# A change to a kernel

A Trainium2 kernel in raw Bass. Each change is traced through the code before it is run; then its result is given, and at the end why.

## The inputs

From the reference program:

~~~python
D_MODEL = 1024
BATCH = 1
SEQ = 256
DEPTH = 1
DEC_BATCH = 8
DEC_SEQ = 8
PAST_LEN = 2048
PAGE_SIZE = 128
D_MIX = D_MODEL
CONV_W = D_MIX // 2
CONV_GROUPS = 8
CONV_K = 3
LRU_W = D_MIX - CONV_W
LRU_HEADS = 8
LRU_HEAD_DIM = LRU_W // LRU_HEADS
LRU_CONV_K = 4
LRU_C = 8.0
N_EXPERTS = 32
TOP_K = 4
D_FF = D_MODEL
SWIGLU_LIMIT = 7.0
SWIGLU_ALPHA = 1.702
MOE_BLOCK = 128
LN_EPS = 1e-5
RMS_EPS = 1e-6
DEEPNORM_ALPHA = (2.0 * DEPTH) ** 0.25
DEEPNORM_BETA = (8.0 * DEPTH) ** -0.25
IN_COLS = 3 * CONV_W + 2 * LRU_W
kernel_name = "hybrid_conv_rglru_moe_decoder_step"
~~~

The reference program's inputs, by name, type and shape:

~~~text
x_prompt: float32 [1, 256, 1024]
x_sample: float32 [8, 8, 1024]
state_conv_a: float32 [1, 8, 2, 512]
state_conv_b: float32 [1, 8, 3, 512]
state_lru_h: float32 [1, 8, 512]
w_in: float32 [1, 1024, 2560]
conv_a_w: float32 [1, 3, 512]
conv_b_w: float32 [1, 4, 512]
conv_b_b: float32 [1, 512]
lru_wa: float32 [1, 8, 64, 64]
lru_ba: float32 [1, 512]
lru_wi: float32 [1, 8, 64, 64]
lru_bi: float32 [1, 512]
lru_lambda: float32 [1, 512]
gn_a: float32 [1, 512]
gn_b: float32 [1, 512]
w_out: float32 [1, 1024, 1024]
ln1_g: float32 [1, 1024]
ln1_b: float32 [1, 1024]
router_w: float32 [1, 1024, 32]
router_b: float32 [1, 32]
exp_w_gate: float32 [1, 32, 1024, 1024]
exp_b_gate: float32 [1, 32, 1024]
exp_w_up: float32 [1, 32, 1024, 1024]
exp_b_up: float32 [1, 32, 1024]
exp_w_down: float32 [1, 32, 1024, 1024]
exp_b_down: float32 [1, 32, 1024]
ln2_g: float32 [1, 1024]
ln2_b: float32 [1, 1024]
~~~

## The kernel

This version passes the check below. Parts that the changes do not touch are left out, as marked.

~~~python
import math
from contextlib import ExitStack
import concourse.bass as bass
from concourse import mybir
P = 128
D = 1024
CH = D // P
SEQ = 256
NB, DS = 8, 8
T = SEQ + NB * DS
TILES = [(0, 128), (128, 128), (256, 64)]
CW = 512
# ... lines 13 to 18 left out
NE, TOPK = 32, 4
UT = 64
MAXU = NE + T * TOPK // UT
TABW = MAXU + 2
HALF = D // 2
SLOTW = 4 * D
NSLOT = 6
# ... lines 26 to 28 left out
BELOW, TAKEN = -3e38, 3e38
X1_SHARES = (1, 2, 1)
# ... lines 31 to 33 left out
ROW_SA, ROW_SB, ROW_H0, ROW_LG, ROW_LB, ROWS = 13, 29, 53, 61, 63, 65
CHAN = 68
OUT_PA, OUT_PB, OUT_PH, OUT_SA, OUT_SB, OUT_SH, OUTS = 0, 2, 5, 6, 22, 46, 54
# ... lines 37 to 50 stand in the diff
    ALU, ACT, AX = mybir.AluOpType, mybir.ActivationFunctionType, mybir.AxisListType
    with ExitStack() as ctx:
        def sb(name, shape, dt=fp32):
            return ctx.enter_context(nc.sbuf_tensor(name, shape, dt))
        def sem(name):
            return ctx.enter_context(nc.semaphore(name))
        ring = sb("ring", [P, NSLOT, SLOTW])
        late_pad = sb("late_pad", [P, SLOTW])
        x = late_pad[:, 0:3 * D].rearrange("p (t n) -> p t n", n=D)
        ln_g = late_pad[:, 3 * D:4 * D]
        xT = sb("xT", [P, CH, T])
        ident = sb("ident", [P, P])
        ones = sb("ones", [P, P])
# ... lines 64 to 68 left out
        member = sb("member", [P, 3, UT], bf16)
# ... lines 70 to 76 left out
        iota_e = sb("iota_e", [P, NE])
        unit_base = sb("unit_base", [P, TABW])
        unit_steps = sb("unit_steps", [P, T // UT - 1])
        iota_s = sb("iota_s", [P, UT])
        part_1 = sb("part_1", [P, 1])
        router_w = sb("router_w", [P, CH, NE])
        router_b = sb("router_b", [P, NE])
        ln_b = sb("ln_b", [P, D])
        stats = sb("stats", [P, 3, 12])
        mean_var = sb("mean_var", [P, 3, 2])
        rstd = sb("rstd", [P, 3])
        shift = sb("shift", [P, 3])
        unit_expert = sb("unit_expert", [1, TABW], i32)
        units_through = sb("units_through", [1, NE], i32)
        last_unit = sb("last_unit", [1, 1], i32)
        AREA = 4 * SLOTW
        area = sb("area", [P, AREA])
        at = [0]
        def carve(parts, *dims):
            n = math.prod(dims)
            v = area[0:parts, at[0]:at[0] + n]
            at[0] += n
            assert at[0] <= AREA, at[0]
            return v if len(dims) == 1 else v.rearrange("p (a b) -> p a b", b=dims[1])
# ... lines 101 to 105 left out
        mult = carve(P, CT, OW)
# ... lines 107 to 118 left out
        sq_sum = carve(P, 2, T)
        mixT = sb("mixT", [P, CH, T])
        rms = sb("rms", [P, 6])[:, :]
# ... lines 122 to 129 stand in the diff
        gates_T = ln_b[:, HALF + HALF // 2:HALF + HALF // 2 + P + UT]
        down_bias = ln_b[:, 0:HALF]
        y_least = ln_b[:, HALF:HALF + HALF // 2].bitcast(bf16)
# ... lines 133 to 139 stand in the diff
        gsum = carve(P, 6)
# ... lines 141 to 151 stand in the diff
        expert_col = carve(P, 1)
        first_place = carve(P, 3)
        gate_rest = carve(P, 3, NE)
# ... lines 155 to 160 left out
        x_parts = [xT_flat[:, k * HALF:(k + 1) * HALF].bitcast(bf16) for k in range(5)] + \
            [mixT_flat[:, k * HALF:(k + 1) * HALF].bitcast(bf16) for k in range(3)]
        x_rows = mixT_flat[:, 3 * HALF:4 * HALF]
        xTu = mixT_flat[:, 4 * HALF:5 * HALF]
# ... lines 165 to 170 stand in the diff
            "params_in gatew_in router_in ln1_in ln2_in "
            "ident_ok four_ok consts_ok pads_ok bd_zero hist_ok "
# ... lines 173 to 185 left out
        slot_loaded = [sem(f"slot_loaded{i}") for i in range(NSLOT)]
        pad_loaded = [sem(f"pad_loaded{i}") for i in range(NSLOT)]
        x_in, x1_ok, ln2_ok = ([sem(f"{n}{t}") for t in range(3)] for n in ("x_in", "x1_ok", "ln2_ok"))
        arrived = [sem(f"arrived{c}") for c in range(CH)]
        piece_in = {3: {0: arrived[0], 3: arrived[1]}, 5: {0: arrived[2], 3: arrived[3]}}
        half_used = [sem(f"half_used{m}") for m in range(3)]
# ... lines 192 to 197 left out
        def slot_src(s, e):
            m = experts[s // 2]
            rows = m[e, (s % 2) * HALF:(s % 2 + 1) * HALF, :] if isinstance(e, int) else \
# ... lines 201 to 209 stand in the diff
        def sample_cols(v_, j):
            w_ = v_[:, j, S0:OW]
            return bass.AP(tensor=w_.tensor, offset=w_.offset, ap=[w_.ap[0], (SEG, NB), (1, DS)])
        @block.sync
        def _(sp):
            for t, (t0, n) in enumerate(TILES):
                src = a["x_prompt"][0, t0:t0 + n, :] if t < 2 else a["x_sample"].rearrange("b s d -> (b s) d")
                sp.dma_start(x[0:n, t, :], src).then_inc(x_in[t], 16)
            for i, (g, s) in enumerate(IN_GROUPS[:3]):
                group = ring[:, s, :].rearrange("p (c n) -> p c n", n=CW)
                if i == 0:
                    for c in range(CH):
                        sp.dma_start(group[:, c, :], w_in_v[:, c, g * CW:(g + 1) * CW])\
                            .then_inc(arrived[c] if c < CH - 1 else slot_loaded[s], 16)
# ... lines 224 to 226 left out
                sp.dma_start(group, w_in_v[:, :, g * CW:(g + 1) * CW]).then_inc(slot_loaded[s], 16)
# ... lines 228 to 236 left out
            for s in range(3):
                sp.dma_start(ring[:, s, :], slot_src(s, 0)).then_inc(slot_loaded[s], 16)
# ... lines 239 to 245 left out
            for i, (g, s) in enumerate(IN_GROUPS[3:]):
                sp.wait_ge(S["proj_done"], CT * (i + 1))
                sp.dma_start(ring[:, s, :].rearrange("p (c n) -> p c n", n=CW),
                             w_in_v[:, :, g * CW:(g + 1) * CW]).then_inc(slot_loaded[s], 16)
            sp.wait_ge(S["proj_done"], 3 * CT)
            sp.dma_start(slot(5), w_out_v[:, CT:CH, :]).then_inc(slot_loaded[5], 16)
            sp.wait_ge(S["proj_done"], 4 * CT)
            sp.dma_start(slot(3), w_out_v[:, 0:CT, :]).then_inc(slot_loaded[3], 16)
            sp.wait_ge(S["proj_done"], 5 * CT)
# ... lines 255 to 264 stand in the diff
            sp.wait_ge(S["states_sb"], 1)
            for name, col, n in (("prompt_conv_a", OUT_PA, 2), ("prompt_conv_b", OUT_PB, 3),
# ... lines 267 to 269 left out
                dst = a[name][0]
                if "conv" in name:
                    dst = dst.rearrange("b k c -> (b k) c")
                sp.dma_start(dst, states_out[col:col + n, :]).then_inc(S["states_dma"], 16)
            for t in range(3):
                sp.wait_ge(x1_ok[t], X1_SHARES[t])
            for g in range(4):
# ... lines 277 to 302 stand in the diff
                if s not in piece_in:
                    sp.dma_start(ring[:, s, :], slot_src(s, NE - 1)).then_inc(slot_loaded[s], 16)
# ... lines 305 to 308 left out
            sp.wait_ge(slot_loaded[4], 16 * (NE - 1 + PRIOR[4]))
# ... lines 310 to 316 left out
            for s in piece_in:
                for piece in piece_in[s].values():
                    sp.wait_ge(piece, 32)
                sp.sem_inc(slot_loaded[s], 16)
            for t, (t0, n) in enumerate(TILES):
                for h_ in range(2):
                    cols = slice(h_ * HALF, (h_ + 1) * HALF)
                    sp.wait_ge(ln2_ok[t], h_ + 1 if t < 2 else 1)
                    dst = a["y_prompt"][0, t0:t0 + n, cols] if t < 2 else \
                        a["y_sample"].rearrange("b s d -> (b s) d")[:, cols]
                    src = result[:, t, cols] if t < 2 else result[UT * h_:UT * h_ + UT, 2, 0:HALF]
                    sp.dma_start(dst, src).then_inc(S["out_dma"], 16)
# ... lines 329 to 331 left out
        def _(pool):
            g = nc.gpsimd
            step = [0]
            def settle(ins):
                step[0] += 1
                ins.then_inc(S["pool_step"], 1)
                pool.wait_ge(S["pool_step"], step[0])
# ... lines 339 to 387 left out
            for j in range(CT):
                last = put_samples(j, OUT_SA, 2, cv_pad[:, j, samples], SEG - 2)
# ... lines 390 to 427 stand in the diff
                    cols = slice(h_ * HALF, (h_ + 1) * HALF)
                    pool.wait_ge(S["ln2_scaled"], 2 * t + h_ + 1)
                    g.tensor_tensor(result[:, t, cols], result[:, t, cols], ln2_b[:, cols], ALU.add)\
                        .then_inc(ln2_ok[t], 1)
        @block.scalar
        def _(act):
            s_ = nc.scalar
            step = [0]
            def settle(ins):
                step[0] += 1
                ins.then_inc(S["act_step"], 1)
                act.wait_ge(S["act_step"], step[0])
# ... lines 440 to 511 left out
            def states_copied():
                act.wait_ge(S["states_psum"], 1)
                s_.copy(states_out, bank[2][0:OUTS, :]).then_inc(S["states_sb"], 1)
# ... lines 515 to 519 left out
            def logit_parts(t):
                n = TILES[t][1]
                act.wait_ge(S["part_psum"], NORM_ORDER.index(t) + 1)
                s_.copy(logit_part[:, t, 0:n], bank[LOGIT_BANKS[t]][:, 0:n]).then_inc(S["part_ok"], 1)
            def root(t):
                n = TILES[t][1]
                act.wait_ge(S["var_ok"], NORM_ORDER.index(t) + 1)
                s_.activation(rstd[0:n, t:t + 1], rstd[0:n, t:t + 1], ACT.Sqrt).then_inc(S["rstd_ok"], 1)
            def normed(t):
                n = TILES[t][1]
                act.wait_ge(S["shift_ok"], NORM_ORDER.index(t) + 1)
                s_.activation(x[0:n, t, :], x[0:n, t, :], ACT.Identity, bias=shift[0:n, t:t + 1],
                              scale=rstd[0:n, t:t + 1]).then_inc(S["norm_ok"], 1)
# ... lines 533 to 541 left out
            x1t(1, 1, 4)
            root(1)
            logit_parts(2)
            logit_parts(1)
            normed(1)
# ... lines 547 to 562 stand in the diff
            act.wait_ge(S["rest_ok"], 3)
            s_.copy(x_parts[7][0:UT, :], rests[0][0:UT]).then_inc(S["mid_ok"], 1)
            s_.copy(x_parts[6][UT:P, :], rests[0][0:UT]).then_inc(S["mid_ok"], 1)
            act.wait_ge(S["banks_open"], 1)
            for t, (t0, n) in enumerate(TILES):
                for h_ in range(2):
                    s_.mul(sum_bank(t, h_), x[0:n, t, h_ * HALF:(h_ + 1) * HALF], ALPHA).then_inc(S["seeded"], 1)
# ... lines 570 to 577 left out
            act.wait_ge(S["tab_ok"], 1)
            n_last = act.value_load(last_unit[0:1, 0:1], min_val=NE - 1, max_val=MAXU - 1)
            def unit(u, more_to_come):
# ... lines 581 to 587 left out
                if more_to_come:
                    act.wait_ge(S["xu_psum"], u + 2)
                    s_.copy(xTu, bank[3][:, :]).then_inc(S["xu_ok"], 1)
# ... lines 591 to 604 left out
            for t in range(2):
# ... lines 606 to 608 left out
                for h_ in range(2):
                    cols = slice(h_ * HALF, (h_ + 1) * HALF)
# ... lines 611 to 616 left out
        def _(dve):
            v = nc.vector
            step = [0]
            def settle(ins):
                step[0] += 1
                ins.then_inc(S["dve_step"], 1)
                dve.wait_ge(S["dve_step"], step[0])
# ... lines 624 to 682 left out
            v.tensor_copy(bias_sel[:, :], four_ident[0:3 * NE, 0:1].to_broadcast([3 * NE, UT])).then_inc(S["sel_ok"], 1)
# ... lines 684 to 689 left out
            for dst, row in ((gained_w, ROW_LG), (shifted_w, ROW_LB)):
                for h_ in range(2):
                    part = slice(4 * h_, 4 * h_ + 4)
                    last = v.tensor_tensor(dst[:, part, :], router_w[:, part, :],
                                           chan[:, :, row + h_].unsqueeze(2).to_broadcast([P, 4, NE]), ALU.mult)
# ... lines 695 to 701 stand in the diff
                dve.wait_ge(S["proj_done"], 3 * CT + j + 1)
                v.tensor_tensor(cv_pad[:, j, HIST:S0], bank[j][:, 0:SEQ], gate_c[:, j, 0:SEQ], ALU.mult)\
# ... lines 704 to 710 left out
            v.scalar_tensor_tensor(mult, tmp, 1.0, mult, ALU.add, ALU.mult).then_inc(S["one_m"], 1)
# ... lines 712 to 722 left out
            v.tensor_tensor_scan(h, decay.rearrange("p c w -> p (c w)"), drive.rearrange("p c w -> p (c w)"),
                                 0.0, ALU.mult, ALU.add).then_inc(S["h_ok"], 1)
# ... lines 725 to 768 left out
            gated_a(1)
            dve.wait_ge(S["rmsb_psum"], 1)
# ... lines 771 to 778 stand in the diff
                n = TILES[t][1]
                for h_ in range(2):
                    src = banks[h_][0:n, :] if t < 2 else banks[h_][UT * h_:UT * h_ + UT, :]
# ... lines 782 to 798 left out
            def inverse_variance(t, n, s):
                settle(v.bn_aggr(mean_var[0:n, t, :], stats[0:n, t, :].rearrange("p (a b) -> p a b", b=6)))
                settle(v.tensor_scalar(rstd[0:n, t:t + 1], mean_var[0:n, t, 1:2], LN_EPS, None, ALU.add))
                v.reciprocal(rstd[0:n, t:t + 1], rstd[0:n, t:t + 1]).then_inc(S[s], 1)
# ... lines 803 to 813 stand in the diff
                v.scalar_tensor_tensor(dst[:, t, :], dst[:, t, :], rstd[:, t:t + 1], ln_b[:, :],
                                       ALU.mult, ALU.add).then_inc(x1_ok[t], 1)
            dve.wait_ge(S["ln1_in"], 32)
            def residual(t):
                n, i = TILES[t][1], NORM_ORDER.index(t)
                dve.wait_ge(S["out_psum"], i + 1)
# ... lines 820 to 823 left out
            def half_residual(t, h_, done):
                cols = slice(h_ * HALF, (h_ + 1) * HALF)
                dve.wait_ge(S["out_psum"], done)
                v.scalar_tensor_tensor(x[:, t, cols], bank[CONV_BANKS[t][h_]][:, :], rms[:, 3 + t:4 + t], x[:, t, cols],
                                       ALU.mult, ALU.add).then_inc(S["resid_ok"], 1)
                dve.wait_ge(S["resid_ok"], done)
                settle(v.bn_stats(stats[:, t, 6 * h_:6 * h_ + 6], x[:, t, cols]))
# ... lines 831 to 848 stand in the diff
            base_logits(2)
            dve.wait_ge(S["x1t_psum"], 1)
            affine(x, 0)
            half_residual(1, 1, 4)
            inverse_variance(1, P, "var_ok")
            best_experts(0)
# ... lines 855 to 883 stand in the diff
                              src[:, :, :].unsqueeze(2).to_broadcast([P, 3, 2, UT]))
# ... lines 885 to 891 stand in the diff
            settle(v.reduce_sum(gsum[:, 3:6], gate_of, AX.X))
            settle(v.reciprocal(gsum[:, 3:6], gsum[:, 3:6]))
            settle(v.tensor_tensor(gate_of, gate_of, gsum[:, 3:6].unsqueeze(2).to_broadcast([P, 3, NE]), ALU.mult))
# ... lines 895 to 899 left out
            dve.wait_ge(S["member_ok"], 1)
            gated_members(first_member, slice(0, 1))
            dve.wait_ge(S["tab_ok"], 1)
            dve.wait_ge(S["gathered"], 1)
            dve.wait_ge(S["gated_ok"], 1)
            for t in range(2):
                dve.wait_ge(S["hi_ok"], t + 1)
                v.tensor_tensor(rests[t], x[:, t, :], x_parts[3 * t], ALU.subtract).then_inc(S["rest_ok"], 1)
            dve.wait_ge(S["rest_ok"], 2)
            dve.wait_ge(S["mid_ok"], 1)
            v.tensor_tensor(x_parts[2], rests[0], x_parts[1], ALU.subtract).then_inc(S["parts_ok"], 1)
# ... lines 911 to 916 left out
            v.tensor_tensor(x_parts[5], rests[1], x_parts[4], ALU.subtract).then_inc(S["parts_ok"], 1)
# ... lines 918 to 921 left out
            n_last = dve.value_load(last_unit[0:1, 0:1], min_val=NE - 1, max_val=MAXU - 1)
            def unit(u, then=None):
                dve.wait_ge(S["gate_done"], u + 1)
                v.tensor_scalar(bank[0][:, :], bank[0][:, :], LIMIT, None, ALU.min).then_inc(S["gate_free"], 1)
# ... lines 926 to 932 stand in the diff
                v.tensor_scalar(bank[1][:, :], bank[1][:, :], LIMIT, -LIMIT, ALU.min, ALU.max)\
                    .then_inc(S["up_free"], 1)
                dve.wait_ge(S["up_free"], u + 1)
                dve.wait_ge(S["glu_ok"], u + 1)
                v.scalar_tensor_tensor(hid, bank[1][:, :], 1.0, hid, ALU.add, ALU.mult).then_inc(S["hid_ok"], 1)
                dve.wait_ge(S["spread_ok"], u + 1)
                if not then:
# ... lines 940 to 942 left out
                    v.reduce_sum(gate_slot[:, :], gate_part[:, :], AX.X).then_inc(S["gate_slot_ok"], 1)
                else:
                    v.reduce_sum(gate_slot[:, :], spread[:, :, 0:4], AX.XY).then_inc(S["gate_slot_ok"], 1)
# ... lines 946 to 948 left out
                    dve.wait_ge(S["member_ok"], u + 2)
                    gated_members(member, next_expert)
                    dve.wait_ge(S["y_hi_ok"], u + 1)
                    v.scalar_tensor_tensor(bank[1][:, :], bank[1][:, :], gate_slot[:, 0:1], y_parts[0],
                                           ALU.mult, ALU.subtract).then_inc(S["y_rest_ok"], 1)
# ... lines 954 to 960 stand in the diff
            for t in range(2):
                halves = [sum_bank(t, h_) for h_ in range(2)]
                dve.wait_ge(S["combined"], t + 1)
                moments(halves, t, P, "ln2_var")
                for h_ in range(2):
                    cols = slice(h_ * HALF, (h_ + 1) * HALF)
                    v.scalar_tensor_tensor(result[:, t, cols], halves[h_], mean_var[:, t, 0:1], ln2_g[:, cols],
                                           ALU.subtract, ALU.mult).then_inc(S["ln2_centred"], 1)
# ... lines 969 to 975 left out
            v.reciprocal(rstd[0:UT, 2:3], rstd[0:UT, 2:3]).then_inc(S["ln2_var"], 1)
# ... lines 977 to 983 left out
        def _(pe):
            mm = nc.tensor.matmul
# ... lines 986 to 1054 left out
            def out_product(t, banks, grp, s):
                t0, n = TILES[t]
# ... lines 1057 to 1077 left out
            def half_product(t, h_):
                t0, n = TILES[t]
# ... lines 1080 to 1097 left out
            def router(t, chunks, copied):
                t0, n = TILES[t]
# ... lines 1100 to 1105 left out
            def logit_sum(t):
                n = TILES[t][1]
                pe.wait_ge(S["part_ok"], NORM_ORDER.index(t) + 1)
                mm(bank[LOGIT_BANKS[t]][0:n, 0:NE], logit_part[:, t, 0:n], four_ident[:, :], start=True, stop=True)\
                    .then_inc(S["logit_psum"], 1)
            def stay_warm(n, b=6):
                for _ in range(n):
                    mm(bank[b][:, 0:CH * NE], ident[:, :], router_w[:, :, :].rearrange("p c e -> p (c e)"),
                       start=True, stop=True)
# ... lines 1115 to 1125 left out
            router(1, lower, 4)
            router(1, upper, 5).then_inc(S["part_psum"], 1)
# ... lines 1128 to 1134 stand in the diff
                for t2 in range(t):
                    mm(bank[6][:, t * NE:(t + 1) * NE], ones_bf[:, :], chosen[:, t2, :],
                       start=t2 == 0, stop=False)
                before_it = earlier_bf[:, :] if t < 2 else earlier_twice[:, :, :].rearrange("p a n -> p (a n)")
# ... lines 1139 to 1144 left out
            def gather():
                for k in range(8):
                    for side in range(2):
                        last = mm(bank[3][side * UT:(side + 1) * UT, :], member[:, k // 3, :],
                                  x_parts[k][:, side * HALF:(side + 1) * HALF], start=k == 0, stop=k == 7,
# ... lines 1150 to 1159 stand in the diff
                for c in range(4):
                    last = nc.tensor.transpose(bank[b][:, c * P:(c + 1) * P],
                                               src.rearrange("p (k c) -> p c k", c=4)[:, c, :], ident[:, :])
                last.then_inc(S[s], 1)
# ... lines 1164 to 1188 stand in the diff
                    if not by_piece:
                        pe.wait_ge(slot_loaded[2 * m + hf], e * 16 + 16 * (PRIOR[2 * m + hf] + 1))
# ... lines 1191 to 1200 left out
                    if hf == 0:
                        last.then_inc(half_used[m], 1)
# ... lines 1203 to 1210 left out
            def gated_biases():
                pe.wait_ge(S["down_bias_in"], 64)
                for g, t, h_ in ((0, 0, 0), (1, 0, 1), (2, 1, 0), (3, 1, 1), (0, 2, 0), (1, 2, 1)):
                    rows = slice(g * NE, (g + 1) * NE)
                    cols = slice(0, P) if t < 2 else slice(P, P + UT)
# ... lines 1216 to 1226 left out
            def last_combine():
                pe.wait_ge(S["spread_ok"], n_last + 1)
                pe.wait_ge(S["y_ok"], n_last + 1)
                for t, (t0, n) in enumerate(TILES):
                    for h_ in range(2):
                        rows = slice(UT * h_, UT * h_ + UT)
                        last = mm(sum_bank(t, h_), spread_last[rows, t * GI + 4:t * GI + 4 + n], y_last[rows, :],
# ... lines 1234 to 1242 stand in the diff
                if more_to_come:
                    pe.wait_ge(S["gates_T_ok"], 1)
                    pe.wait_ge(S["parts_ok"], 3)
                    pe.wait_ge(S["low_zero"], 1)
                    pe.wait_ge(S["member_ok"], u + 2)
# ... lines 1248 to 1261 left out
            def later_units(first, end):
                with pe.Fori(first, end) as before:
                    e = pe.value_load(unit_expert[0:1, bass.ds(before + 1, 1)], min_val=0, max_val=NE - 1)
# ... lines 1265 to 1270 stand in the diff
            later_units(BIAS_AFTER, n_last - 1)
            e = pe.value_load(unit_expert[0:1, bass.ds(n_last, 1)], min_val=0, max_val=NE - 1)
            pe.wait_ge(S["spread_ok"], n_last)
# ... lines 1274 to 1297 left out
~~~

## The check

Each version is built for the chip and then run in the instruction-level simulator with its race detector on. The run must end, and the outputs must be finite and agree with the reference within bounds. A version can fail by a data race, a semaphore race, a deadlock, NaN or inf, wrong values, a read of memory that it has not written, or a refusal by the build. The simulator fills memory that was never written with NaN and refuses most reads of bytes that still belong to an earlier tile.

## Change 1, to the kernel above

~~~diff
--- before.py
+++ after.py
@@ -37,14 +37,17 @@
 IN_GROUPS = [(3, 3), (4, 4), (2, 5), (0, 3), (1, 4)]
 LRU_BANKS = [(4, 5), (6, 1), (0, 0)]
 CONV_BANKS = [(2, 3), (4, 5), (0, 0)]
-LOGIT_BANKS = [1, 7, 3]
+LOGIT_BANKS = [1, 4, 3]
+CONST_COL, COUNT_COL = UT, 2 * 128
 SUM_BANKS = [(5, 6), (7, 4), (2, 2)]
 PRIOR = [0, 0, 0, 3, 2, 2]
 FIRST_BANKS = (4, 5, 6, 7)
 NORM_ORDER = (0, 2, 1)
 GI = 4 + 128
 BIAS_AFTER = 20
-LOOP_END = 27
+EARLY, LATE, LATER_BY = slice(2, 10), slice(10, 18), 8
+LOOP_END = 28
+DIRECT = 2
 def hybrid_layer(nc, a):
     fp32, bf16 = mybir.dt.float32, mybir.dt.bfloat16
     i32, u32 = mybir.dt.int32, mybir.dt.uint32
@@ -122,8 +125,8 @@
         states = sb("states", [P, CT, 64])[:, :, :]
         pads = [area[:, i * SLOTW:(i + 1) * SLOTW] for i in range(4)] + [late_pad[:, :]]
         result = area[:, 0:3 * D].rearrange("p (t n) -> p t n", n=D)
-        ln2_g, ln2_b = (area[:, 3 * SLOTW + i * D:3 * SLOTW + (i + 1) * D] for i in range(2))
-        pair_g, pair_b = (area[:, 3 * SLOTW + 2 * D + i * HALF:3 * SLOTW + 2 * D + (i + 1) * HALF] for i in range(2))
+        ln2_g, ln2_b = (area[:, SLOTW + i * D:SLOTW + (i + 1) * D] for i in range(2))
+        pair_g, pair_b = (area[:, SLOTW + 2 * D + i * HALF:SLOTW + 2 * D + (i + 1) * HALF] for i in range(2))
         unit_area = sb("unit_area", [P, 4 * HALF])
         place = sb("place", [P, 3, NE])[:, :, :]
         gate_of = sb("gate_of", [P, 3, NE])[:, :, :]
@@ -133,7 +136,6 @@
         area, AREA = unit_area, 4 * HALF
         at[0] = 0
         logit_part = carve(P, 3, P)
-        logits = carve(P, 3, NE + 8 - TOPK)
         replaced = carve(P, 3, NE + 8 - TOPK)
         top_v = carve(P, 3, 8)
         exps = carve(P, 3, NE)
@@ -141,11 +143,15 @@
         gained_w = carve(P, CH, NE)
         shifted_w = logit_part[:, 0:2, :].rearrange("p t (a e) -> p (t a) e", e=NE)
         const_part = carve(P, 2 * NE)
-        logit_const = carve(P, 2 * NE)
+        logit_offset = carve(P, NE)
         logit_base = carve(P, 3, NE)
         more = carve(P, NE, T // UT - 1)
         n_more = carve(P, NE)
         ends = carve(P, NE + 1)
+        more_at = carve(P, NE)
+        swapped = carve(P, LATER_BY)
+        moved = carve(P, LATER_BY)
+        start_of = carve(P, NE)
         pos = carve(P, 3, NE)
         first_member = carve(P, 3, UT)
         ended = carve(P, NE)
@@ -165,6 +171,7 @@
         states_out = mixT_flat[0:OUTS, 0:CW]
         bias_raw = mixT_flat[0:3 * NE, 0:2 * D].rearrange("p (m n) -> p m n", m=2)
         chosen = sb("chosen", [P, 3, NE], bf16)
+        expert_at = sb("expert_at", [1, NE], i32)
         gate_part = sb("gate_part", [P, 3])
         bank = [ctx.enter_context(nc.psum_tensor(f"bank{i}", [P, 512], fp32)) for i in range(8)]
         S = {n: sem(n) for n in (
@@ -201,9 +208,11 @@
                 m[bass.ds(e, 1), (s % 2) * HALF:(s % 2 + 1) * HALF, :].rearrange("o k n -> (o k) n")
             return rows.rearrange("(p c) n -> p (c n)", p=P)
         def pad_of(e, s):
-            return pads[(NSLOT * (e - 1) + s) % len(pads)]
+            return pads[(NSLOT * (e - 1) + s - DIRECT) % len(pads)]
         def slot(s):
             return ring[:, s, :].rearrange("p (c n) -> p c n", n=D)
+        def logits(t):
+            return bank[LOGIT_BANKS[t]][:, 0:NE + 8 - TOPK]
         def sum_bank(t, h_):
             b = bank[SUM_BANKS[t][h_]]
             return b[:, :] if t < 2 else b[UT * h_:UT * h_ + UT, :]
@@ -255,10 +264,10 @@
             sp.dma_start(ring[:, 4, :], slot_src(4, 0)).then_inc(slot_loaded[4], 16)
             sp.wait_ge(S["sqa_ok"], 1)
             sp.wait_ge(S["states_ok"], 1)
-            for s in range(3):
+            for s in range(DIRECT, DIRECT + 3):
                 sp.dma_start(pad_of(1, s), slot_src(s, 1)).then_inc(pad_loaded[s], 16)
             sp.wait_ge(S["rmsa_psum"], 1)
-            sp.dma_start(pad_of(1, 3), slot_src(3, 1)).then_inc(pad_loaded[3], 16)
+            sp.dma_start(pad_of(1, 5), slot_src(5, 1)).then_inc(pad_loaded[5], 16)
             for s, done, n in ((5, "lru_psum", 3), (3, "out_psum", 4)):
                 sp.wait_ge(S[done], n)
                 sp.dma_start(ring[:, s, :], slot_src(s, 0)).then_inc(slot_loaded[s], 16)
@@ -277,26 +286,35 @@
                 h_ = g % 2
                 sp.dma_start(down_bias[g * NE:(g + 1) * NE, :], a["exp_b_down"][0][:, h_ * HALF:(h_ + 1) * HALF])\
                     .then_inc(S["down_bias_in"], 16)
-            def pad_load(s, e, dst):
+            def pad_load(s, e, dst, expert):
                 if s < NSLOT - 1:
                     sp.wait_ge(slot_loaded[s + 1], e * 16 + 16 * PRIOR[s + 1])
                 else:
                     sp.wait_ge(slot_loaded[0], e * 16 + 16)
                 sp.sem_inc(S["sp_step"], 1)
-                sp.dma_start(dst, slot_src(s, e)).then_inc(pad_loaded[s], 16)
+                sp.dma_start(dst, slot_src(s, expert)).then_inc(pad_loaded[s], 16)
+            sp.wait_ge(S["tab_ok"], 1)
+            used = sp.value_load(units_through[0:1, 0:1], min_val=1, max_val=MAXU)
+            for s, done in ((0, half_used[0]), (1, S["gate_done"])):
+                sp.wait_ge(done, used)
+                sp.sem_inc(S["sp_step"], 1)
+                sp.dma_start(ring[:, s, :], slot_src(s, 1)).then_inc(slot_loaded[s], 16)
             sp.wait_ge(S["seeded"], 6)
             sp.wait_ge(S["parts_ok"], 3)
-            sp.dma_start(pad_of(1, 4), slot_src(4, 1)).then_inc(pad_loaded[4], 16)
-            pad_load(5, 1, pad_of(1, 5))
-            with sp.Fori(2, LOOP_END, len(pads)) as e:
+            second = sp.value_load(expert_at[0:1, 2:3], min_val=0, max_val=NE - 1)
+            sp.dma_start(pad_of(2, 0), slot_src(0, second)).then_inc(pad_loaded[0], 16)
+            for s in range(1, NSLOT):
+                pad_load(s, 2, pad_of(2, s), second)
+            with sp.Fori(3, LOOP_END, len(pads)) as e:
                 for k in range(len(pads)):
+                    expert = sp.value_load(expert_at[0:1, bass.ds(e + k, 1)], min_val=0, max_val=NE - 1)
                     for s in range(NSLOT):
-                        pad_load(s, e + k, pad_of(2 + k, s))
+                        pad_load(s, e + k, pad_of(3 + k, s), expert)
             for last in range(LOOP_END, NE - 1):
                 for s in range(NSLOT):
-                    pad_load(s, last, pad_of(last, s))
+                    pad_load(s, last, pad_of(last, s), last)
             for s in range(3):
-                pad_load(s, NE - 1, pad_of(NE - 1, s))
+                pad_load(s, NE - 1, pad_of(NE - 1, s), NE - 1)
             used = sp.value_load(units_through[0:1, NE - 2:NE - 1], min_val=1, max_val=MAXU)
             for s, done in ((3, S["up_done"]), (4, half_used[2]), (5, S["y_done"])):
                 sp.wait_ge(done, used)
@@ -390,38 +408,43 @@
             last.then_inc(S["states_ok"], 1)
             pool.wait_ge(S["ln1_in"], 32)
             pool.wait_ge(S["norm_ok"], 1)
+            pool.wait_ge(x1_ok[0], 1)
             settle(g.tensor_tensor(x[0:UT, 2, :], x[0:UT, 2, :], ln_g[0:UT, :], ALU.mult))
             g.tensor_tensor(x[0:UT, 2, :], x[0:UT, 2, :], ln_b[0:UT, :], ALU.add).then_inc(x1_ok[2], 1)
             pool.wait_ge(x1_ok[2], 1)
             pool.wait_ge(S["norm_ok"], 2)
-            settle(g.tensor_tensor(x[:, 1, HALF:], x[:, 1, HALF:], ln_g[:, HALF:], ALU.mult))
-            settle(g.tensor_tensor(x[:, 1, HALF:], x[:, 1, HALF:], ln_b[:, HALF:], ALU.add))
-            pool.sem_inc(x1_ok[1], 1)
+            for h_ in range(2):
+                cols = slice(h_ * HALF, (h_ + 1) * HALF)
+                settle(g.tensor_tensor(x[:, 1, cols], x[:, 1, cols], ln_g[:, cols], ALU.mult))
+                g.tensor_tensor(x[:, 1, cols], x[:, 1, cols], ln_b[:, cols], ALU.add).then_inc(x1_ok[1], 1)
+            pool.wait_ge(x1_ok[1], 2)
             pool.wait_ge(S["out_psum"], 4)
             g.memset(x_parts[7][UT:P, :], 0.0).then_inc(S["low_zero"], 1)
             pool.wait_ge(S["tab_ok"], 1)
             pool.wait_ge(S["parts_ok"], 3)
             pool.wait_ge(S["low_zero"], 1)
-            def move_pads(e, before, src, slots=NSLOT):
+            def move_pads(e, before, src, slots=range(NSLOT)):
                 used = pool.value_load(units_through[0:1, before], min_val=1, max_val=MAXU)
                 freed = (half_used[0], S["gate_done"], half_used[1], S["up_done"], half_used[2], S["y_done"])
-                for s in range(slots):
-                    pool.wait_ge(pad_loaded[s], e * 16)
+                for s in slots:
+                    pool.wait_ge(pad_loaded[s], (e - (s < DIRECT)) * 16)
                     pool.wait_ge(freed[s], used)
                     pool.sem_inc(S["pool_step"], 1)
-                    before_it = (s - 1) % NSLOT
-                    pool.wait_ge(slot_loaded[before_it], (e - (s == 0)) * 16 + 16 * (PRIOR[before_it] + 1))
-                    pool.sem_inc(S["pool_step"], 1)
+                    if s > slots[0] or s == 0:
+                        before_it = (s - 1) % NSLOT
+                        pool.wait_ge(slot_loaded[before_it], (e - (s == 0)) * 16 + 16 * (PRIOR[before_it] + 1))
+                        pool.sem_inc(S["pool_step"], 1)
                     for c in range(3):
                         g.tensor_copy(ring[:, s, c * D:(c + 1) * D], src(s)[:, c * D:(c + 1) * D])
                     g.tensor_copy(ring[:, s, 3 * D:], src(s)[:, 3 * D:]).then_inc(slot_loaded[s], 16)
-            move_pads(1, slice(0, 1), lambda s: pad_of(1, s))
-            with pool.Fori(2, LOOP_END, len(pads)) as e:
+            move_pads(1, slice(0, 1), lambda s: pad_of(1, s), range(DIRECT, NSLOT))
+            move_pads(2, slice(1, 2), lambda s: pad_of(2, s))
+            with pool.Fori(3, LOOP_END, len(pads)) as e:
                 for k in range(len(pads)):
-                    move_pads(e + k, bass.ds(e + (k - 1), 1), lambda s, k=k: pad_of(2 + k, s))
+                    move_pads(e + k, bass.ds(e + (k - 1), 1), lambda s, k=k: pad_of(3 + k, s))
             for last in range(LOOP_END, NE - 1):
                 move_pads(last, slice(last - 1, last), lambda s, last=last: pad_of(last, s))
-            move_pads(NE - 1, slice(NE - 2, NE - 1), lambda s: pad_of(NE - 1, s), 3)
+            move_pads(NE - 1, slice(NE - 2, NE - 1), lambda s: pad_of(NE - 1, s), range(3))
             pool.wait_ge(S["ln2_in"], 96)
             for t in range(2):
                 for h_ in range(2):
@@ -547,16 +570,20 @@
             states_copied()
             for i, t in enumerate(NORM_ORDER):
                 act.wait_ge(S["top_ok"], i + 1)
-                s_.activation(exps[:, t, :], logits[:, t, 0:NE], ACT.Exp, bias=gsum[:, t:t + 1])\
+                s_.activation(exps[:, t, :], logits(t)[:, 0:NE], ACT.Exp, bias=gsum[:, t:t + 1])\
                     .then_inc(S["exp_ok"], 1)
-            act.wait_ge(S["out_psum"], 4)
-            for t, (t0, n) in enumerate(TILES):
+            def high_part(t):
+                n = TILES[t][1]
                 act.wait_ge(x1_ok[t], X1_SHARES[t])
                 s_.copy(x_parts[3 * t][0:n, :], x[0:n, t, :]).then_inc(S["hi_ok"], 1)
+            act.wait_ge(S["out_psum"], 4)
+            high_part(0)
             act.wait_ge(S["gathered"], 1)
             s_.copy(x_rows, bank[3][:, :]).then_inc(S["rows_ok"], 1)
             act.wait_ge(S["xu_psum"], 1)
             s_.copy(xTu, bank[3][:, :]).then_inc(S["xu_ok"], 1)
+            high_part(1)
+            high_part(2)
             for t in range(2):
                 act.wait_ge(S["rest_ok"], t + 1)
                 s_.copy(x_parts[3 * t + 1], rests[t]).then_inc(S["mid_ok"], 1)
@@ -695,7 +722,6 @@
             settle(last)
             v.reduce_sum(const_part[:, 0:NE], gained_w.rearrange("p c e -> p e c"), AX.X)
             v.reduce_sum(const_part[:, NE:], shifted_w.rearrange("p c e -> p e c"), AX.X)
-            v.memset(logits[:, :, NE:], BELOW)
             dve.wait_ge(S["gelu_t"], 1)
             settle(v.scalar_tensor_tensor(gl, arg, 1.0, gl, ALU.add, ALU.mult))
             def masked_v(j):
@@ -771,8 +797,7 @@
             inv_rms_in(0, "rmsb_in")
             gated_a(2)
             gated_a(3)
-            v.tensor_copy(logit_const[:, 0:NE], bank[7][:, UT:UT + NE])
-            v.tensor_tensor(logit_const[:, NE:], bank[7][:, UT + NE:UT + 2 * NE], router_b[:, :], ALU.add)
+            v.tensor_tensor(logit_offset, bank[7][:, CONST_COL + NE:CONST_COL + 2 * NE], router_b[:, :], ALU.add)
             dve.wait_ge(S["squared"], 1)
             v.reduce_sum(sq_sum[:, 1, :], sq.rearrange("p c t -> p t c"), AX.X).then_inc(S["sqa_ok"], 1)
             def add_product(t, banks, col, s):
@@ -803,11 +828,11 @@
             def base_logits(t):
                 n, i = TILES[t][1], NORM_ORDER.index(t)
                 dve.wait_ge(S["rstd_ok"], i + 1)
-                v.scalar_tensor_tensor(shift[0:n, t:t + 1], mean_var[0:n, t, 0:1], -1.0, rstd[0:n, t:t + 1],
-                                       ALU.mult, ALU.mult).then_inc(S["shift_ok"], 1)
+                v.tensor_scalar(shift[0:n, t:t + 1], mean_var[0:n, t, 0:1], rstd[0:n, t:t + 1], -1.0,
+                                ALU.mult, ALU.mult).then_inc(S["shift_ok"], 1)
                 dve.wait_ge(S["shift_ok"], i + 1)
-                settle(v.scalar_tensor_tensor(logit_base[0:n, t, :], logit_const[0:n, 0:NE], shift[0:n, t:t + 1],
-                                              logit_const[0:n, NE:], ALU.mult, ALU.add))
+                settle(v.scalar_tensor_tensor(logit_base[0:n, t, :], bank[7][0:n, CONST_COL:CONST_COL + NE],
+                                              shift[0:n, t:t + 1], logit_offset[0:n], ALU.mult, ALU.add))
             def affine(dst, t):
                 settle(v.scalar_tensor_tensor(dst[:, t, :], dst[:, t, :], mean_var[:, t, 0:1], ln_g[:, :],
                                               ALU.subtract, ALU.mult))
@@ -831,18 +856,21 @@
             def best_experts(t):
                 n, i = TILES[t][1], NORM_ORDER.index(t)
                 dve.wait_ge(S["logit_psum"], i + 1)
-                settle(v.scalar_tensor_tensor(logits[0:n, t, 0:NE], bank[LOGIT_BANKS[t]][0:n, 0:NE], rstd[0:n, t:t + 1],
+                settle(v.scalar_tensor_tensor(logits(t)[0:n, 0:NE], logits(t)[0:n, 0:NE], rstd[0:n, t:t + 1],
                                               logit_base[0:n, t, :], ALU.mult, ALU.add))
                 if n < P:
-                    settle(v.tensor_copy(logits[n:P, t, 0:NE], logits[0:n, t, 0:NE]))
-                settle(v.max(top_v[:, t, :], logits[:, t, 0:NE]))
+                    settle(v.tensor_copy(logits(t)[n:P, 0:NE], logits(t)[0:n, 0:NE]))
+                v.memset(logits(t)[:, NE:], BELOW)
+                settle(v.max(top_v[:, t, :], logits(t)[:, 0:NE]))
                 settle(v.memset(top_v[:, t, TOPK:], BELOW))
-                settle(v.match_replace(replaced[:, t, :], top_v[:, t, :], logits[:, t, :], TAKEN))
-                v.tensor_tensor(chosen[:, t, :], replaced[:, t, 0:NE], logits[:, t, 0:NE], ALU.not_equal)\
+                settle(v.match_replace(replaced[:, t, :], top_v[:, t, :], logits(t), TAKEN))
+                v.tensor_tensor(chosen[:, t, :], logits(t)[:, 0:NE], replaced[:, t, 0:NE], ALU.not_equal)\
                     .then_inc(S["chosen_ok"], 1)
                 v.tensor_scalar(gsum[:, t:t + 1], top_v[:, t, 0:1], -1.0, None, ALU.mult).then_inc(S["top_ok"], 1)
             residual(0)
             settle(v.memset(ends[:, 0:1], 0.0))
+            place_of_row = bank[6][:, COUNT_COL:COUNT_COL + UT]
+            settle(v.tensor_scalar(place_of_row, iota_s[:, :], 1.0, None, ALU.add))
             residual(2)
             half_residual(1, 0, 3)
             base_logits(0)
@@ -855,29 +883,43 @@
             base_logits(1)
             best_experts(2)
             best_experts(1)
-            dve.wait_ge(S["norm_ok"], 2)
-            settle(v.tensor_tensor(x[:, 1, 0:HALF], x[:, 1, 0:HALF], ln_g[:, 0:HALF], ALU.mult))
-            v.tensor_tensor(x[:, 1, 0:HALF], x[:, 1, 0:HALF], ln_b[:, 0:HALF], ALU.add).then_inc(x1_ok[1], 1)
-            def members(dst, where, u):
+            def members(where, u):
                 for t in range(3):
-                    last = v.tensor_scalar(dst[:, t, :], iota_s[:, :], unit_base[:, u], where(t),
+                    last = v.tensor_scalar(member[:, t, :], iota_s[:, :], unit_base[:, u], where(t),
                                            ALU.add, ALU.is_equal)
                 last.then_inc(S["member_ok"], 1)
             dve.wait_ge(S["rank_psum"], 1)
             rank = bank[6][:, 0:3 * NE].rearrange("p (t e) -> p t e", e=NE)
             settle(v.scalar_tensor_tensor(first_place[:, :], rank[:, :, 0], 1.0, chosen[:, :, 0], ALU.add, ALU.mult))
-            members(first_member, lambda t: first_place[:, t:t + 1], slice(0, 1))
+            for t in range(3):
+                last = v.tensor_scalar(first_member[:, t, :], place_of_row, first_place[:, t:t + 1], None,
+                                       ALU.is_equal)
+            last.then_inc(S["member_ok"], 1)
             counts = bank[6][:, 3 * NE:4 * NE]
             settle(v.tensor_tensor(more, counts.unsqueeze(2).to_broadcast([P, NE, T // UT - 1]),
                                    unit_steps[:, :].unsqueeze(1).to_broadcast([P, NE, T // UT - 1]), ALU.is_gt))
+            v.reduce_sum(more_at, more, AX.X)
             settle(v.reduce_sum(n_more, more, AX.X))
-            settle(v.tensor_tensor_scan(ends[:, 1:NE + 1], n_more, ones[:, 0:NE], 0.0, ALU.add, ALU.add))
+            v.tensor_tensor(swapped, n_more[:, EARLY], n_more[:, LATE], ALU.is_gt)
+            v.tensor_tensor(more_at[:, EARLY], n_more[:, EARLY], n_more[:, LATE], ALU.min)
+            settle(v.tensor_tensor(more_at[:, LATE], n_more[:, EARLY], n_more[:, LATE], ALU.max))
+            settle(v.tensor_tensor_scan(ends[:, 1:NE + 1], more_at, ones[:, 0:NE], 0.0, ALU.add, ALU.add))
+            v.tensor_copy(start_of, ends[:, 0:NE])
+            v.tensor_copy(expert_at[:, :], iota_e[0:1, :])
             v.tensor_copy(units_through[:, :], ends[0:1, 1:NE + 1])
             v.tensor_scalar(last_unit[:, :], ends[0:1, NE:NE + 1], -1.0, None, ALU.add)
             v.tensor_scalar(ended, ends[:, 1:NE + 1], part_1[:, 0:1], None, ALU.is_lt)
-            settle(v.scalar_tensor_tensor(pos, ends[:, 0:NE].unsqueeze(1).to_broadcast([P, 3, NE]), float(UT),
+            settle(v.tensor_tensor(moved, ends[:, LATE], ends[:, EARLY], ALU.subtract))
+            v.reduce_sum(expert_col, ended, AX.X).then_inc(S["expert_col_ok"], 1)
+            settle(v.tensor_tensor(moved, moved, swapped, ALU.mult))
+            v.scalar_tensor_tensor(expert_at[:, EARLY], swapped[0:1], float(LATER_BY), iota_e[0:1, EARLY],
+                                   ALU.mult, ALU.add)
+            v.scalar_tensor_tensor(expert_at[:, LATE], swapped[0:1], float(-LATER_BY), iota_e[0:1, LATE],
+                                   ALU.mult, ALU.add)
+            v.tensor_tensor(start_of[:, EARLY], ends[:, EARLY], moved, ALU.add)
+            settle(v.tensor_tensor(start_of[:, LATE], ends[:, LATE], moved, ALU.subtract))
+            settle(v.scalar_tensor_tensor(pos, start_of.unsqueeze(1).to_broadcast([P, 3, NE]), float(UT),
                                           rank, ALU.mult, ALU.add))
-            v.reduce_sum(expert_col, ended, AX.X).then_inc(S["expert_col_ok"], 1)
             settle(v.scalar_tensor_tensor(place, pos, 1.0, chosen[:, :, :], ALU.add, ALU.mult))
             def gated_members(src, e):
                 v.tensor_copy(scatter[:, :, :].rearrange("p t (h s) -> p t h s", h=2),
@@ -885,7 +927,7 @@
                 v.tensor_copy(gate_and_ident[:, :, 0:4].unsqueeze(2), gate_parts[:, :, e, :])\
                     .then_inc(S["gated_ok"], 1)
             dve.wait_ge(S["expert_psum"], 1)
-            v.tensor_scalar(unit_expert[:, :], bank[0][0:1, 0:TABW], float(NE - 1), None, ALU.min)\
+            v.tensor_scalar(unit_expert[:, :], bank[1][0:1, 0:TABW], float(NE - 1), None, ALU.min)\
                 .then_inc(S["tab_ok"], 1)
             dve.wait_ge(S["exp_ok"], 3)
             settle(v.tensor_tensor(gate_of, exps, chosen[:, :, :], ALU.mult))
@@ -926,7 +968,7 @@
                 if then:
                     next_expert, next_unit = then
                     dve.wait_ge(S["gated_ok"], u + 1)
-                    members(member, lambda t: place[:, t, next_expert], next_unit)
+                    members(lambda t: place[:, t, next_expert], next_unit)
                 dve.wait_ge(S["sig_done"], u + 1)
                 v.tensor_tensor(hid, bank[0][:, :], sig, ALU.mult).then_inc(S["glu_ok"], 1)
                 dve.wait_ge(S["up_done"], u + 1)
@@ -954,7 +996,8 @@
                     dve.wait_ge(S["y_mid_ok"], u + 1)
                     v.tensor_tensor(y_parts[2], bank[1][:, :], y_parts[1], ALU.subtract).then_inc(S["y_ok"], 1)
             with dve.Fori(0, n_last) as u:
-                e = dve.value_load(unit_expert[0:1, bass.ds(u + 1, 1)], min_val=0, max_val=NE - 1)
+                at_place = dve.value_load(unit_expert[0:1, bass.ds(u + 1, 1)], min_val=0, max_val=NE - 1)
+                e = dve.value_load(expert_at[0:1, bass.ds(at_place, 1)], min_val=0, max_val=NE - 1)
                 unit(u, (bass.ds(e, 1), bass.ds(u + 1, 1)))
             unit(n_last)
             dve.wait_ge(S["ln2_in"], 96)
@@ -1128,7 +1171,7 @@
             logit_sum(2)
             logit_sum(1)
             states_rows()
-            stay_warm(4)
+            stay_warm(8)
             pe.wait_ge(S["states_sb"], 1)
             pe.wait_ge(S["chosen_ok"], 3)
             for t, (t0, n) in enumerate(TILES):
@@ -1150,10 +1193,13 @@
                                   skip_group_check=True)
                 last.then_inc(S["gathered"], 1)
             def first_gather():
-                for t, (t0, n) in enumerate(TILES):
+                for t in NORM_ORDER:
+                    n = TILES[t][1]
                     for side in range(2):
+                        if t == 1:
+                            pe.wait_ge(x1_ok[t], side + 1)
                         last = mm(bank[3][side * UT:(side + 1) * UT, :], first_member[0:n, t, :],
-                                  x[0:n, t, side * HALF:(side + 1) * HALF], start=t == 0, stop=t == 2,
+                                  x[0:n, t, side * HALF:(side + 1) * HALF], start=t == 0, stop=t == 1,
                                   skip_group_check=True)
                 last.then_inc(S["gathered"], 1)
             def transposed(b, src, s):
@@ -1164,25 +1210,27 @@
             def open_bank(b):
                 return mm(bank[b][:, :], ones_bf[0:3 * NE, :], bias_parts[:, 0, 0:HALF], start=True, stop=True)
             pe.wait_ge(S["bias_split"], 1)
-            for b in (5, 7, 4, 2):
+            for b in (5, 7):
                 open_bank(b)
-            for t in range(3):
-                pe.wait_ge(x1_ok[t], X1_SHARES[t])
+            for t in (0, 2):
+                pe.wait_ge(x1_ok[t], 1)
             pe.wait_ge(S["member_ok"], 1)
             first_gather()
-            pe.wait_ge(S["expert_col_ok"], 1)
-            mm(bank[0][0:1, 0:TABW], expert_col[0:TABW, :], ident[0:TABW, 0:TABW], start=True, stop=True)\
-                .then_inc(S["expert_psum"], 1)
-            open_bank(6).then_inc(S["banks_open"], 1)
+            open_bank(2)
             pe.wait_ge(S["rows_ok"], 1)
             transposed(3, x_rows, "xu_psum")
+            pe.wait_ge(S["exp_ok"], 3)
+            open_bank(4)
+            pe.wait_ge(S["expert_col_ok"], 1)
+            mm(bank[1][0:1, 0:TABW], expert_col[0:TABW, :], ident[0:TABW, 0:TABW], start=True, stop=True)\
+                .then_inc(S["expert_psum"], 1)
             def gates_transposed():
+                pe.wait_ge(S["tab_ok"], 1)
+                open_bank(6).then_inc(S["banks_open"], 1)
                 pe.wait_ge(S["gated_ok"], 1)
                 for t, (t0, n) in enumerate(TILES):
                     last = nc.tensor.transpose(bank[3][0:NE, t0:t0 + n], gate_of[0:n, t, :], ident[0:n, 0:n])
                 last.then_inc(S["gates_T_psum"], 1)
-            pe.wait_ge(S["tab_ok"], 1)
-            n_last = pe.value_load(last_unit[0:1, 0:1], min_val=NE - 1, max_val=MAXU - 1)
             def product(b, m, left, s, e, between=None, pieces=False):
                 for hf in range(2):
                     by_piece = pieces and 2 * m + hf in piece_in
@@ -1234,9 +1282,9 @@
                                   start=False, stop=True, skip_group_check=True)
                     last.then_inc(S["combined"], 1)
             def unit(u, e, results=None, more_to_come=True):
-                pe.wait_ge(S["xu_ok"], u + 1)
                 pe.wait_ge(S["sel_ok"], u + 1)
                 biased(0, 0)
+                pe.wait_ge(S["xu_ok"], u + 1)
                 product(0, 0, xTu, "gate_done", e, between=results)
                 biased(1, 1).then_inc(S["gu_bias_used"], 1)
                 product(1, 1, xTu, "up_done", e, pieces=not more_to_come)
@@ -1265,6 +1313,7 @@
                     pe.wait_ge(S["spread_ok"], before + 1)
                     unit(before + 1, e, lambda: combine(before))
             unit(0, 0, gates_transposed)
+            n_last = pe.value_load(last_unit[0:1, 0:1], min_val=NE - 1, max_val=MAXU - 1)
             pe.wait_ge(S["seeded"], 6)
             later_units(0, BIAS_AFTER)
             gated_biases()
~~~

### Trace

1. Hunks in order.
   - LOGIT_BANKS[1] goes from 7 to 4; constants for bank 7/6 columns, the place permutation, LOOP_END 28 and DIRECT 2 appear.
   - ln2 views move to pad 1.
   - `logits` leaves SBUF and becomes a view of banks 1, 4, 3; new scratch and `expert_at` appear.
   - `pad_of` shifts by DIRECT.
   - SP loads slots 0 and 1 of place 1 directly; the pads of places 2 to 27 use `expert_at`.
   - Pool takes both halves of x[1]; `move_pads` takes a slot range.
   - ACT reads `logits(t)` from PSUM for Exp; the `high_part` calls are reordered.
   - DVE reads constants from bank 7, writes logits in PSUM, puts `place_of_row` in bank 6 and swaps experts between places.
   - PE: `stay_warm(8)`, a reordered first gather, open banks and the expert table (now bank 1), and moved waits for `tab_ok` and `xu_ok`.

2. Scratch space. Removed: logits 3*36 = 108 and 32 of logit_const. Added: 32+8+8+32 = 80. `unit_area` use falls by 60 elements, so the assert cannot newly fire. `expert_at` adds 128 bytes per partition; the full sum cannot be formed from the printed lines.

3. Do pads collide? Place 1 slots 2..5 give pads 0..3; place 2 slot 0 gives (6+0-2)%5 = 4, late_pad, loaded after `seeded` 6 and `parts_ok` 3. Place 2 slot 1 gives pad 0, last used by place 1 slot 2. `pad_load(1, 2)` waits slot_loaded[2] >= 32, which is that move. Slot 5 of place 2 waits slot_loaded[0] >= 48, the move of place 2 slot 0. The loop 3, 8, 13, 18, 23 covers places 3..27, and 30 loads per trip are a multiple of 5. The pads hold.

4. Counts for slots 0 and 1: place 1 is a direct DMA, 16 to 32, issued after half_used[0] or gate_done reaches `used`. Pool's place 2 move waits pad_loaded[0] >= (2-1)*16 and half_used[0] >= units_through[1], which PE reaches only after slot_loaded[0] >= 32. The last place, 31, waits pad_loaded[0] >= 480, and places 2..31 give 30 loads. SP blocking for expert 0 cannot hang, as expert 0's loads precede it in the queue.

5. Is the permutation consistent? If swapped, more_at takes the minimum early and the maximum late. Columns 2..9 of `ends` are starts of places 2..9. start_of[EARLY] gains ends[LATE]-ends[EARLY], and expert_at[EARLY] gains 8. DVE maps a place through `expert_at` before choosing members; PE uses the place only in printed slot waits. All `expert_at` writes are settled before `tab_ok`, which SP and DVE wait for. Values agree.

6. Operands. The Trainium skill's PSUM page allows a VectorE instruction one PSUM tensor input. `logits(t)` pairs with SBUF `logit_base`, `top_v` or `replaced`; bank 7 pairs with `logit_offset`; `place_of_row` takes an SBUF pointer. Outputs in PSUM are fp32. The unsettled memset of columns 32..35 completes before the settled `v.max` after it, ahead of match_replace.

7. Bank 6: `stay_warm` writes columns 0..255 and rank 0..127, while `place_of_row` sits at 256..319, and a start clears bits, not data. The DVE write comes before `half_residual(1, 1, 4)`, which feeds `rstd_ok` and the later top values; the printed `stay_warm(8)` follows `logit_sum(1)`. Any call in lines 1115-1125 cannot be judged. `open_bank(6)` now follows `tab_ok`, after DVE's rank reads.

8. Bank 1: ACT reads logits(0) there. PE writes the expert table after `pe.wait_ge(S["exp_ok"], 3)`, so that read is over. DVE's table read ends before `tab_ok`, awaited in `gates_transposed`, the `between` of unit 0's gate product, ahead of `biased(1, 1)`. Bank 4: the same exp_ok wait stands before `open_bank(4)`. Bank 7: the last base_logits read precedes chosen_ok 3, awaited before `open_bank(7)`.

9. Bank 3 is logits(2). Its new reader is `s_.activation(exps[:, t, :], logits(t)[:, 0:NE], ACT.Exp, ...)`, on ACT, which for t=2 is the second trip (`top_ok` 2, `exp_ok` 2). The next writer is `first_gather`: `mm(bank[3][side * UT:(side + 1) * UT, :], ...)` with start on t=0, covering all 512 columns and both partition halves. Is the read ordered before the write?
   - PE's waits before it: states_sb 1, chosen_ok 3, bias_split 1, x1_ok[0] and x1_ok[2], member_ok 1, then x1_ok[1] within the t=1 part.
   - `states_sb` comes from `states_copied()`, which ACT issues before the three Exps.
   - `chosen_ok` and `member_ok` come from DVE, whose `dve.wait_ge(S["exp_ok"], 3)` stands only after `tab_ok`, itself after the expert table, which PE writes after the gather.
   - x1_ok[0] comes from DVE's `affine`; x1_ok[2] and x1_ok[1] from Pool, which waits norm_ok 1 and 2. ACT's `normed(1)` precedes the Exps.
   - `bias_split` has its producer in left-out lines. ACT lines from the Exps through the `gathered` wait are printed and do not raise it, and ACT cannot raise it after a wait that PE must satisfy later.
   
   PE's own `exp_ok` 3 wait stands after `first_gather` and `transposed(3, ...)`. No printed edge puts Exp(2) before the gather.

10. Is the gap real in the machine's terms? ACT can lag after `states_copied()` while DVE goes on through best_experts(1), the rank and `member_ok`; nothing holds PE. In the old code Exp read `logits` in SBUF, so bank 3 had no ACT reader then: DVE's read of bank 3 ended before chosen_ok. The PSUM page says a TensorE write and a ScalarE access to one bank and quadrant together raise a collision, so semaphores must guard the bank. Timing usually favours ACT, but ordering is absent.

11. Elsewhere: Pool's x1 halves wait x1_ok[0], so DVE's affine(0) is done with ln_b; PE waits each half by `side + 1`. `xu_ok` moved below `biased(0, 0)` touches only bank 0. ACT's `high_part(1)` after xu_psum does not block PE, which needs only rows_ok and xu_ok.

12. Weighing: pads, counts, permutation and operands close on their lines. The one open place is bank 3, where ACT's Exp for t=2 and PE's first gather have no ordering wait in the printed code. The forecast is a data race on that PSUM bank, with some doubt because some waits are in left-out lines.

Verdict before the run: it fails with a data race (chance of passing: 30 in 100).

### Result

The version failed with a data race.

~~~text
PsumBankConflict: PSUM bank conflict (core 0): PE WRITE(bank3) and the earlier Activation READ(bank3) both use PSUM bank 3, partitions 0-31, and nothing orders them: the earlier instruction is Activation instruction #84 and engine PE is only synchronized with Activation instructions through #82.
Prior Instruction I-1480 : ACT Activation wait:S[top_ok]>=2 out=[dt.float32@unit_area_set+580:[[2048, 128], [1, 32]]] in=[dt.float32@bank3_set:[[512, 128], [1, 32]], dt.float32@unit_area_set+614:[[2048, 128], [1, 1]], 1, 0] func=ActivationFunctionType.Exp  update:S[exp_ok]++1
Current Instruction I-2536 :  PE Matmult wait:S[member_ok]>=1 out=[dt.float32@bank3_set:[[512, 64], [1, 512]]] in=[dt.float32@late_pad_set:[[4096, 128], [1, 512]], dt.float32@unit_area_set+1435:[[2048, 128], [1, 64]]] start_tensor_calc=True stop_tensor_calc=False tile_size=(128, 64) tile_position=(0, 0) 
~~~

## Trying a fix

Step 9 found it: I-1480 is Exp for t=2, raising `exp_ok` to 2; I-2536 is the gather's first matmul into bank 3. PE holds Activation only through #82, not #84. PE needs `exp_ok` 2 before `first_gather()`; banks 1 and 4 already have 3.

~~~diff
--- before.py
+++ after.py
@@ -1216,4 +1216,5 @@
                 pe.wait_ge(x1_ok[t], 1)
             pe.wait_ge(S["member_ok"], 1)
+            pe.wait_ge(S["exp_ok"], 2)
             first_gather()
             open_bank(2)
~~~

`exp_ok` reaches 2 only when the Exp for t=2 has read bank 3, so the gather's write is ordered after it. The Exps need `top_ok` from DVE and nothing from the gather, so no cycle arises. The third increment follows the counted two on ACT. The remaining risk is a second fault hidden later, in the pad schedule, the place permutation or left-out lines; the printed counts close, so passing is likelier. Chance of passing: 83 in 100.

The patched version passed the check.

The pass confirms that the wait on `exp_ok` 2 closes the reported pair and that no second fault stood behind it in the simulator; the patched version was not run on a chip. The patch cures the fault and keeps every line of the change. It gives up only the gather's freedom to start ahead of that Exp. Moving the existing `pe.wait_ge(S["exp_ok"], 3)` above `first_gather()` would also serve, with more order.

## Why change 1 failed

The rule, from the PSUM page of the Trainium skill, is that a TensorE write and a ScalarE read of one bank and quadrant at once collide, with an error and wrong data. Before the change Exp read the SBUF carve `logits`, so this read did not touch bank 3. A chip whose ACT lags would be harmed; not run.

The trace in hindsight. The forecast was right. Step 9 decided it, naming the exact pair, bank and missing wait; step 10 rightly tied it to the bank rule. In step 10, "no ACT reader" holds only for the stretch between `logit_parts(2)` and the gather: in the old code too `logit_parts(2)` copies from bank 3 on ACT, and `part_ok` orders that read before PE's `logit_sum(2)`. In step 11, "needs only rows_ok and xu_ok" is too narrow: later, in unit 0, PE also waits `parts_ok` 3, which DVE raises only after `hi_ok` 2, that is, after ACT's `high_part(1)`. No hang follows, since `high_part(1)` waits only for `x1_ok[1]`, which PE has already awaited in the gather.

The result settles the doubt over `bias_split`, whose producer is in left-out lines: it gives PE no order after that Exp. The patched version keeps the pad counts, place permutation, PSUM operands and the uses of banks 1, 4, 6 and 7, so no fault in them showed in the simulator. Step 7 left calls in unprinted lines open, and step 2 could not form the SBUF total; the pass covers both.

To carry over. When a value moves from SBUF into a PSUM bank that is reused later, list each engine that reads or writes it there and find, for the next access to that bank and quadrant by another engine, a wait, direct or through other engines, on that read or write or on a later compute instruction or drain of the same engine; a wait on an earlier instruction of that engine, or on a trailing nop alone, does not cover it.
